# Two-layer modulated transformer trunk with latent attention and neighbourhood attention

A Trainium2 kernel in Tile, and a series of changes to it. Each change is traced through the code, then its result is given.

The kernel runs two layers over 256 context and 256 latent tokens: a modulated norm, latent (MLA) attention, neighbourhood attention with a positional bias, gated output projections and a squared-ReLU MLP. The projection weights are streamed through "raw" tiles and split into F32R hi and lo parts, and `mm3` adds three TensorE products per contraction block into one PSUM bank. PSUM is divided by tag: three single banks "psA", two "psC", one "psD", and one two-bank tile "psB" whose halves `ps("B")` hands out one by one or `psp` hands out together. ScalarE and VectorE evacuate the banks and run the softmaxes, GpSimd helps with the norms, while DMAs bring in weights and park `xT` and the gates in DRAM. Tile generates the semaphores and holds back a tile's first write until a slot of its tag is free.

## The inputs

The reference program's inputs, by name, type and shape:

~~~text
x: float32 [1, 256, 1024]
c: float32 [1, 1024]
ctx: float32 [1, 256, 1024]
c_ctx: float32 [1024]
w_ada: float32 [2, 1024, 6144]
b_ada: float32 [2, 6144]
g_attn: float32 [2, 1024]
w_in: float32 [2, 1024, 4640]
g_qa: float32 [2, 768]
w_uq: float32 [2, 768, 768]
g_kva: float32 [2, 256]
w_ukv: float32 [2, 256, 1024]
g_mla_q: float32 [2, 96]
g_mla_k: float32 [2, 96]
g_na_q: float32 [2, 64]
g_na_k: float32 [2, 64]
rpb: float32 [2, 8, 15, 31]
w_mla_o: float32 [2, 512, 1024]
w_na_o: float32 [2, 512, 1024]
w_out: float32 [2, 1024, 1024]
g_mlp: float32 [2, 1024]
w_ff1: float32 [2, 1024, 4096]
w_ff2: float32 [2, 4096, 1024]
~~~

## The kernel

This version passes the check below. Parts that the changes do not touch are left out, as marked.

~~~python
from contextlib import ExitStack, nullcontext
import concourse.bass as bass
import concourse.tile as tile
from concourse import mybir
from concourse._compat import with_exitstack
F32 = mybir.dt.float32
F32R = mybir.dt.float32r
AF = mybir.ActivationFunctionType
ALU = mybir.AluOpType
AX = mybir.AxisListType.X
D = 1024
KD = 8
DEPTH = 2
LC = 256
LX = 256
TT = LC + LX
GW = 64
ROWS = LX // GW
NH = 8
NOPE = 64
RD = 32
HD = 64
QK = NOPE + RD
QL = 768
KVL = 256
DFF = 4096
OFF_CQ = 2 * D
OFF_CKV = OFF_CQ + QL
OFF_KR = OFF_CKV + KVL
OFF_NA = OFF_KR + RD
RW = 31
RPB = 15 * RW
EPS = 1e-6
NRAW, NHL, NTMP = 5, 3, 5
NG0 = 6
CQ = ((0,1,2),(3,4,5),())
NSP = (4, 4, 4)
QSC = float(QK) ** -0.5
NSC = float(HD) ** -0.5
@with_exitstack
def trunk(ctx: ExitStack, tc, t):
    nc = tc.nc
    PSUM = bass.MemoryType.PSUM
    const = ctx.enter_context(tc.tile_pool(name="const", bufs=1))
    wp = ctx.enter_context(tc.tile_pool(name="w", bufs=1))
    act = ctx.enter_context(tc.tile_pool(name="act", bufs=1))
    sp = ctx.enter_context(tc.tile_pool(name="sp", bufs=1))
    pp = ctx.enter_context(tc.tile_pool(name="pp", bufs=1, space=PSUM))
    BANKS = {"A": 3, "C": 2, "D": 1}
    def ps(tag):
        if tag == "B":
            if not halves:
                t2 = psp()
                halves.extend((t2[:, 0], t2[:, 1]))
            return halves.pop(0)
        return pp.tile([128, 512], F32, tag="ps" + tag, name="ps" + tag, bufs=BANKS[tag])
    halves = []
    def psp():
        halves.clear()
        return pp.tile([128, 2, 512], F32, tag="psB", name="psB", bufs=1)
    cyc = [0]
    def psx():
        cyc[0] += 1
        return ps("ABACBAC"[cyc[0] % 7])
    ident = const.tile([128, 128], F32, name="ident")
    nc.sync.dma_start(out=ident, in_=t["ident"])
    rev = const.tile([128, 128], F32, name="rev")
    wmask = const.tile([128, GW], F32, name="wmask")
    ropec = const.tile([128, 2, 2, RD], F32, name="ropec")
    ropeq = const.tile([128, DEPTH, 2, 2, RD], F32, name="ropeq")
    gqr = const.tile([128, DEPTH, RD], F32, name="gqr")
    gkr = const.tile([128, DEPTH, RD], F32, name="gkr")
    gcm = const.tile([QK, DEPTH], F32, name="gcm")
    gcn = const.tile([128, DEPTH], F32, name="gcn")
    def bc(ap2d):
        return bass.AP(tensor=ap2d.tensor, offset=ap2d.offset, ap=[[0, 128]] + list(ap2d.ap))
    ones = const.tile([128, 4], F32, name="ones")
    nc.vector.memset(ones[:, 0:1], 1.0 / D)
# ... lines 79 to 81 left out
    mhalf = const.tile([128, 1], F32, name="mhalf")
    nc.vector.memset(mhalf, -0.5)
    NPR = 48 + 8 + 8 + 6 + 2
    prow = [const.tile([NPR, 128], F32, name=f"prow{l}") for l in range(DEPTH)]
    crow = const.tile([16, 128], F32, name="crow")
    pT = const.tile([128, DEPTH, NPR], F32, name="pT")
    cT = const.tile([128, 16], F32, name="cT")
    xT_d = tc.dram_tile([128, KD, TT], F32, name="xT_d")
    g_d = tc.dram_tile([128, 16, TT], F32, name="g_d")
    def mm3(out, sh, sl, mh, ml, first, last):
        nc.tensor.matmul(out, sh, mh, start=first, stop=False)
        nc.tensor.matmul(out, sh, ml, start=False, stop=False)
        nc.tensor.matmul(out, sl, mh, start=False, stop=last)
    def raw_tile():
        return wp.tile([128, 1024], F32, tag="raw", name="raw", bufs=NRAW)
    def hl_tile():
        hi = wp.tile([128, 1024], F32R, tag="whi", name="whi", bufs=NHL)
        lo = wp.tile([128, 1024], F32R, tag="wlo", name="wlo", bufs=NHL)
        return hi, lo
    def v3(tl, k, n):
        return tl[:, : k * n].rearrange("p (k n) -> p k n", k=k)
    def wraw(w, k0, kc, c0, cols, alt=None):
        raw = v3(alt() if alt else raw_tile(), kc, cols)
        nc.sync.dma_start(
            out=raw,
            in_=w[k0 * 128:(k0 + kc) * 128, c0:c0 + cols].rearrange("(k p) f -> p k f", p=128),
        )
        return raw
    def wsplit(src, k, n):
        hi, lo = hl_tile()
        hi, lo = v3(hi, k, n), v3(lo, k, n)
        nc.scalar.activation(out=hi, in_=src, func=AF.Copy)
        nc.vector.tensor_tensor(out=lo, in0=src, in1=hi.bitcast(F32), op=ALU.subtract)
        return hi, lo
    def proj_a(w, k0, kc, f0, nf, moves, cols, evac, bank=None):
        mh, ml = moves
        N = cols.stop - cols.start
        per = 8 // kc
        for f in range(0, nf, per):
            raw = wraw(w, k0, kc, (f0 + f) * 128, per * 128)
            h, lo = wsplit(raw, kc, per * 128)
            for j in range(per):
                fs = slice(j * 128, (j + 1) * 128)
                o = (ps(bank[(f + j) % len(bank)]) if bank else psx())[:, :N]
                for k in range(kc):
                    mm3(o, h[:, k, fs], lo[:, k, fs], mh(k)[:, cols], ml(k)[:, cols], k == 0, k == kc - 1)
# ... lines 128 to 131 left out
    def step(n=1):
        while n and side:
            if next(side[0], side) is side:
                side.pop(0)
            else:
                n -= 1
    def rsqrt(dst, src):
        n = 1
        for d in src.shape[1:]:
            n *= d
        e = mhalf[:, 0:1].to_broadcast([128, n])
        return nc.gpsimd.tensor_tensor(out=dst, in0=src, in1=e, op=ALU.pow)
    silu = const.tile([128, KD, 32], F32, name="silu")
    modT = [const.tile([128, 48, 2], F32, name=f"modT{l}") for l in range(DEPTH)]
    A1 = [const.tile([128, KD, 2], F32, name=f"A1_{l}") for l in range(DEPTH)]
    A2 = [const.tile([128, KD, 2], F32, name=f"A2_{l}") for l in range(DEPTH)]
    G1 = [const.tile([128, KD, 2], F32, name=f"G1_{l}") for l in range(DEPTH)]
    def mod_use(l, j, f, n, m):
        if j in (1, 4):
            go = 48 if j == 1 else 56
            A = (A1 if j == 1 else A2)[l]
            nc.vector.scalar_tensor_tensor(
                out=A[:, f:f + n, :], in0=m, scalar=1.0,
                in1=pT[:, l, go + f:go + f + n].unsqueeze(2).to_broadcast([128, n, 2]),
                op0=ALU.add, op1=ALU.mult)
        if j == 2:
            nc.vector.tensor_scalar(out=G1[l][:, f:f + n, :], in0=m, scalar1=0.5, scalar2=None, op0=ALU.mult)
    def ada_unit(l, j, f, bank="C", alt=None, defer=False, n=2):
        c0 = j * 8 + f
        o = ps(bank)
        for r in range(2):
            raw = wraw(t["w_ada"][l], r * 4, 4, c0 * 128, n * 128, alt)
            for g in range(4):
                k = r * 4 + g
                nc.tensor.matmul(
                    o[32 * g:32 * g + 32, :n * 128], silu[:, k], raw[:, g],
                    start=(r == 0), stop=(r == 1),
                    tile_position=(0, 32 * g),
                )
        s = sp.tile([128, 256], F32, tag="ada", name="ada", bufs=2)
# ... lines 172 to 188 left out
    def ada_side(parts, acc):
        for l, j in parts:
# ... lines 191 to 206 left out
            s = sp.tile([128, TT], F32, tag="tmp", name="ada", bufs=NTMP)
# ... lines 208 to 219 left out
    def r_tok(acc, T, col):
        nt = T // 128
        o = ps("D")
        for i in range(nt):
            nc.tensor.matmul(o[:, i:i + 1], acc[:, i * 128:(i + 1) * 128], ones[:, col:col + 1],
                             start=True, stop=True)
        ms = sp.tile([128, 4], F32, tag="ms", name="ms", bufs=2)
        nc.vector.tensor_scalar(out=ms[:, :nt], in0=o[:, :nt], scalar1=EPS, scalar2=None, op0=ALU.add)
        r = sp.tile([128, 4], F32, tag="rt", name="rt", bufs=4)
        rsqrt(r[:, :nt], ms[:, :nt])
        return r
    def r_bcast(r, T, bank="D"):
        o = ps(bank)
        for i in range(T // 128):
            nc.tensor.matmul(o[:, i * 128:(i + 1) * 128], r[:, i:i + 1].to_broadcast([128, 128]), ident,
                             start=True, stop=True)
        return o
    def sumsq(xT, T):
        acc = sp.tile([128, TT], F32, tag="acc", name="acc", bufs=2)
        for k in range(KD):
            sq = sp.tile([128, TT], F32, tag="tmp", name="sq", bufs=NTMP)
            if k == 0:
                nc.scalar.activation(out=acc[:, :T], in_=xT[:, k, :], func=AF.Square)
            else:
                nc.scalar.activation(out=sq[:, :T], in_=xT[:, k, :], func=AF.Square)
                nc.vector.tensor_tensor(out=acc[:, :T], in0=acc[:, :T], in1=sq[:, :T], op=ALU.add)
        return acc
    def norm_apply(k, xT, R, A, SH, hh, hl, streams):
        T = streams[-1][1].stop
        u = sp.tile([128, TT], F32, tag="tmp", name="u", bufs=NTMP)
        for s, c in streams:
            nc.vector.scalar_tensor_tensor(out=u[:, c], in0=xT[:, k, c], scalar=A[:, k, s:s + 1],
                                           in1=R[:, c], op0=ALU.mult, op1=ALU.mult)
        for s, c in streams:
            nc.scalar.activation(out=hh[:, k, c], in_=u[:, c], func=AF.Identity, bias=SH[:, k, s:s + 1])
        for s, c in streams:
            nc.vector.scalar_tensor_tensor(out=hl[:, k, c], in0=u[:, c], scalar=SH[:, k, s:s + 1],
                                           in1=hh[:, k, c].bitcast(F32), op0=ALU.add, op1=ALU.subtract)
    def atile(tag, T=TT, dt=F32R, n=8):
        a = act.tile([128, 4096], dt, tag=tag, name=tag, bufs=2 if tag in "hG" else 1)
        return a[:, :n * T].rearrange("p (k n) -> p k n", k=n)
    def load_rows(l, eng):
        o = 0
        for src, n in ((t["b_ada"][l], 48), (t["g_attn"][l], 8), (t["g_mlp"][l], 8), (t["g_qa"][l], 6),
                       (t["g_kva"][l], 2)):
            eng.dma_start(out=prow[l][o:o + n, :], in_=src.rearrange("(r q) -> r q", q=128))
            o += n
    def rows_t(l):
        o = ps("D")
        nc.tensor.transpose(o[:, :NPR], prow[l], ident[:NPR, :NPR])
        nc.vector.tensor_copy(pT[:, l, :], o[:, :NPR])
    warm = const.tile([128, 1], F32, name="warm")
    nc.scalar.activation(out=warm, in_=mhalf, func=AF.Exp)
    nc.sync.dma_start(out=crow[0:8, :], in_=t["c"][0].rearrange("(r q) -> r q", q=128))
    nc.sync.dma_start(out=crow[8:16, :], in_=t["c_ctx"].rearrange("(r q) -> r q", q=128))
    pre_ctx = ExitStack()
    xpool = pre_ctx.enter_context(tc.tile_pool(name="pre", bufs=1))
    xT = xpool.tile([128, KD, TT], F32, name="xT")
    gcm2 = xpool.tile([NOPE, DEPTH], F32, name="gcm2")
    gcn2 = xpool.tile([128, DEPTH], F32, name="gcn2")
    xrow = act.tile([128, 4096], F32, tag="G", name="xrow", bufs=2).rearrange("p (i d) -> p i d", i=4)
    for i in range(4):
        src = t["ctx"] if i < 2 else t["x"]
        nc.sync.dma_start(out=xrow[:, i], in_=src[0, (i % 2) * 128:(i % 2 + 1) * 128, :])
    load_rows(0, nc.scalar)
    o = ps("D")
    nc.tensor.transpose(o[:, :16], crow, ident[:16, :16])
    nc.vector.tensor_copy(cT, o[:, :16])
    nc.vector.memset(silu, 0.0)
    e = const.tile([128, 16], F32, name="e")
# ... lines 290 to 292 left out
    for z in range(2):
        cs = slice(8 - 8 * z, 16 - 8 * z)
        nc.vector.tensor_tensor(out=silu[:, :, z], in0=cT[:, cs], in1=e[:, cs], op=ALU.mult)
    rows_t(0)
    def late_consts():
# ... lines 298 to 307 left out
        dma(out=wmask, in_=t["wmask"])
        load_rows(1, nc.gpsimd)
        keep, v = tc.keep_in_program_order, nc.vector
        keep(v.memset(gcm[NOPE:QK, :], 1.0))
        keep(v.tensor_scalar(out=gqr, in0=gqr, scalar1=QSC, scalar2=None, op0=ALU.mult))
        keep(v.scalar_tensor_tensor(out=gcm[0:NOPE], in0=gcm[0:NOPE], scalar=QSC, in1=gcm2, op0=ALU.mult, op1=ALU.mult))
        keep(v.scalar_tensor_tensor(out=gcn, in0=gcn, scalar=NSC, in1=gcn2, op0=ALU.mult, op1=ALU.mult))
        for l in range(DEPTH):
            keep(v.tensor_tensor(out=ropeq[:, l].rearrange("p a b d -> p (a b) d"),
                                 in0=ropec.rearrange("p a b d -> p (a b) d"),
                                 in1=gqr[:, l, :].unsqueeze(1).to_broadcast([128, 4, RD]), op=ALU.mult))
    def load_xT(k):
        o = ps("AAABBABA"[k])
        for i in range(4):
            nc.tensor.transpose(o[:, i * 128:(i + 1) * 128], xrow[:, i, k * 128:(k + 1) * 128], ident)
        if k % 2:
            nc.vector.tensor_copy(xT[:, k, :], o)
        else:
            nc.scalar.activation(out=xT[:, k, :], in_=o, func=AF.Copy)
    for k in range(KD):
        load_xT(k)
    ss0 = const.tile([128, 4], F32, name="ss0")
    for i in range(4):
        junk = xpool.tile([128, D], F32, tag="junk", name="junk", bufs=1)
        nc.scalar.activation(out=junk, in_=xrow[:, i], func=AF.Square, accum_out=ss0[:, i:i + 1])
    nc.vector.tensor_scalar(out=ss0, in0=ss0, scalar1=1.0 / D, scalar2=EPS, op0=ALU.mult, op1=ALU.add)
    r0 = sp.tile([128, 4], F32, tag="rt", name="rt", bufs=4)
    r0_ins = rsqrt(r0, ss0)
    R0p = r_bcast(r0, TT, "A")
    R0 = sp.tile([128, TT], F32, tag="acc", name="R0", bufs=2)
    nc.vector.tensor_copy(R0, R0p)
    spare = act.tile([128, 6144], F32, tag="M", name="spare", bufs=1).rearrange("p (i n) -> p i n", i=6)
    nalt = [0]
    def alt():
        nalt[0] += 1
        return spare[:, nalt[0] % 6]
    both = [(0, slice(0, LC)), (1, slice(LC, TT))]
    fill = []
    def filler(n, bank="C"):
        flush()
        for _ in range(min(n, len(fill))):
            ada_unit(*fill.pop(0), bank, None, True)
    def rms_x(xT, T, n):
        n = min(n, len(fill))
        left = list(range(6))
        if n:
            sp_ = act.tile([128, 6144], F32, tag="M", name="spare", bufs=1).rearrange("p (i n) -> p i n", i=6)
        done = [0]
        def unit():
            pend = list(ada_late)
            ada_late.clear()
            if done[0] < n:
                done[0] += 1
                ada_unit(*fill.pop(0), "C", lambda: sp_[:, left.pop(0)] if left else raw_tile(), True)
            for p in pend:
                p()
        acc = sumsq(xT, T)
        unit()
        unit()
        r = r_tok(acc, T, 0)
        unit()
        R = r_bcast(r, T)
        unit()
        unit()
        return R
    def flush():
        while ada_late:
            ada_late.pop(0)()
    for l in range(DEPTH):
        last = l == DEPTH - 1
        c_lat = slice(LC, TT)
        c_all = slice(0, TT)
        c_q = c_lat if last else c_all
        TQ = c_q.stop - c_q.start
        q0 = c_q.start // 128
        nq = TQ // 128
        w_in = t["w_in"][l]
        SH1, SH2, GT2 = modT[l][:, 0:8, :], modT[l][:, 24:32, :], modT[l][:, 40:48, :]
        if l == 0:
            R = R0
        else:
            R = rms_x(xT, TT, NSP[2])
        hh, hl = atile("h"), atile("h")
        halves.clear()
        cqp = [ps("A"), ps("A"), ps("A"), ps("B"), ps("B"), ps("C") if l else ps("C")]
        groups = ((0, 1), (1, 1), (2, 2), (4, 2), (6, 2)) if l == 0 else ((0, 2), (2, 2), (4, 2), (6, 2))
        def ada2(gi):
            if l == 0 and gi < len(groups):
                k, n = groups[gi]
                ada_unit(0, 1, k, "C", alt, n=n)
                ada_unit(0, 0, k, "D", alt, n=n)
        ada2(0)
        for gi, (k0, n) in enumerate(groups):
            ks = range(k0, k0 + n)
            raws = [wraw(w_in, k, 1, OFF_CQ, QL) for k in ks]
            ada2(gi + 1)
            for k, raw in zip(ks, raws):
                norm_apply(k, xT, R, A1[l], SH1, hh, hl, both)
                wh, wl = wsplit(raw, 1, QL)
                for f in range(6):
                    fs = slice(f * 128, (f + 1) * 128)
                    mm3(cqp[f][:, :TQ], wh[:, 0, fs], wl[:, 0, fs], hh[:, k, c_q], hl[:, k, c_q],
                        k == 0, k == KD - 1)
        if l == 0:
            fill += [(1, j, f) for j in (4,3,5) for f in range(0, 8, 2)]
        if l == 0:
            with tc.issue_after(r0_ins.ins):
                late_consts()
        nc.sync.dma_start(out=xT_d, in_=xT)
        pre_ctx.close()
        ap_ctx = ExitStack()
        ap = ap_ctx.enter_context(tc.tile_pool(name=f"attn{l}", bufs=1))
        ch, cl = atile("G"), atile("G")
        def lat_evac(f, g, src, cols, acc, first):
            n = cols.stop - cols.start
            sq = acc if first else sp.tile([128, TT], F32, tag="tmp", name="sq", bufs=NTMP)
            nc.scalar.activation(out=sq[:, :n], in_=src, func=AF.Square)
            if not first:
                nc.vector.tensor_tensor(out=acc[:, :n], in0=acc[:, :n], in1=sq[:, :n], op=ALU.add)
            nc.scalar.activation(out=ch[:, f, cols], in_=src, func=AF.Copy, scale=g)
            nc.vector.scalar_tensor_tensor(out=cl[:, f, cols], in0=src, scalar=g,
                                           in1=ch[:, f, cols].bitcast(F32), op0=ALU.mult, op1=ALU.subtract)
        acck = sp.tile([128, TT], F32, tag="acc", name="acck", bufs=2)
        def ckv_evac(f, o):
            lat_evac(6 + f, pT[:, l, 70 + f:71 + f], o, c_all, acck, f == 0)
        mqk = act.tile([128, 6144], F32, tag="M", name="mqk", bufs=1)
        mqk = mqk.rearrange("p (t h d) -> p t h d", t=8, h=NH)
        mq, mk = mqk[:, 0:4], mqk[:, 4:8]
        mv = ap.tile([128, 4, NH, HD], F32, tag="v", name="mv", bufs=1)
        kr = ap.tile([128, 4, RD], F32, tag="kr", name="kr", bufs=1)
        krs = ap.tile([128, 4], F32, tag="krs", name="krs", bufs=1)
        def proj_b(load, nk, act_h, act_l, toks, N, evac):
            tiles = [load(i) for i in range(nk)]
            total = sum(len(x[2]) for x in tiles)
            for p0 in range(0, len(toks), 2):
                pair = toks[p0:p0 + 2]
                outs = [ps("A")[:, :N] for _ in pair]
                n = 0
                for wh, wl, ks in tiles:
                    for j, k in enumerate(ks):
                        for o, tk in zip(outs, pair):
                            cs = slice(tk * 128, (tk + 1) * 128)
                            mm3(o, act_h(k)[:, cs], act_l(k)[:, cs], wh[:, j], wl[:, j], n == 0, n == total - 1)
                        n += 1
                for o, tk in zip(outs, pair):
                    evac(tk, o)
        H = lambda k: hh[:, k]
        Lo = lambda k: hl[:, k]
        def loader(w, k0, c0, W, kper, kc):
            def f(i):
                raw = wraw(w, k0 + i * kper, kper, c0, W)
                h, lo = wsplit(raw, kper, W)
                return h, lo, list(range(i * kper, (i + 1) * kper))
            return f
        def small(tag, n=8, bufs=4):
            return sp.tile([128, n], F32, tag=tag, name=tag, bufs=bufs)
        def sqt():
            return sp.tile([128, TT], F32, tag="tmp", name="sq", bufs=NTMP)
        def head_ss(dst, src, n, dim, scale=1.0):
            sq = sqt()[:, :n * dim].rearrange("p (h d) -> p h d", h=n)
            nc.scalar.activation(out=sq, in_=src, func=AF.Square, scale=scale)
            nc.vector.tensor_reduce(out=dst, in_=sq, op=ALU.add, axis=AX)
        def fin_r(dst, ss, dim):
            nc.gpsimd.tensor_scalar(out=ss, in0=ss, scalar1=1.0 / dim, scalar2=EPS, op0=ALU.mult, op1=ALU.add)
            rsqrt(dst, ss)
        def hstat(name):
            return ap.tile([128, 4, NH], F32, name=name)
        def rope(z, tab, lt, n):
            a = sp.tile([128, 256], F32, tag="ro", name="ro", bufs=2)[:, :n * RD].rearrange("p (h d) -> p h d", h=n)
            b = sp.tile([128, 256], F32, tag="ro", name="ro", bufs=2)[:, :n * RD].rearrange("p (h d) -> p h d", h=n)
            cs = tab[:, lt, 0, :].unsqueeze(1).to_broadcast([128, n, RD])
            sn = tab[:, lt, 1, :].unsqueeze(1).to_broadcast([128, n, RD])
            nc.gpsimd.tensor_tensor(out=a, in0=z, in1=cs, op=ALU.mult)
            nc.gpsimd.tensor_tensor(out=b, in0=z, in1=sn, op=ALU.mult)
            for half in range(2):
# ... lines 483 to 487 left out
        def kr_evac(_, o):
            z = sp.tile([128, TT], F32, tag="tmp", name="krT", bufs=NTMP)
            nc.scalar.activation(out=z[:RD, :], in_=o[:RD, :], func=AF.Copy)
            krT.append(z)
        krT = []
        def kr_tok():
            z = krT[0]
            o2 = ps("D")
            for tk in range(4):
                nc.tensor.transpose(o2[:, tk * RD:(tk + 1) * RD], z[:RD, tk * 128:(tk + 1) * 128], ident[:RD, :RD])
# ... lines 498 to 505 left out
        accq = sp.tile([128, TT], F32, tag="acc", name="accq", bufs=2)
        def ckv_kr_evac(f, o):
            for q in CQ[f]:
                lat_evac(q, pT[:, l, 64 + q:65 + q], cqp[q][:, :TQ], c_q, accq, q == CQ[0][0])
            (ckv_evac if f < 2 else kr_evac)(f, o)
# ... lines 511 to 513 left out
        def gate_evac(f, o):
            g = sp.tile([128, TT], F32, tag="tmp", name="g", bufs=NTMP)
            nc.scalar.activation(out=g[:, :TQ], in_=o, func=AF.Tanh, scale=0.5)
            nc.scalar.dma_start(out=g_d[:, f, :TQ], in_=g[:, :TQ])
        ngate = [0]
        def gates(n, bank="A"):
            for _ in range(n):
                f = ngate[0]
                proj_a(w_in, 0, KD, f, 1, (H, Lo), c_q, lambda _, o: gate_evac(f, o), bank)
                ngate[0] += 1
        qrs, krr, krz = hstat("qrs"), hstat("krr"), hstat("krz")
        def q_stat(tk):
            fin_r(qrs[:, tk, :], qrs[:, tk, :], QK)
            nc.gpsimd.tensor_scalar(out=qrs[:, tk, :], in0=qrs[:, tk, :], scalar1=rq[:, tk - q0:tk - q0 + 1],
                                    scalar2=0.0, op0=ALU.mult, op1=ALU.add)
        def q_fin(tk):
            z = mq[:, tk, :, NOPE:QK]
            if tk >= 2:
                rope(z, ropeq[:, l], tk - 2, NH)
            else:
                nc.gpsimd.tensor_tensor(out=z, in0=z, in1=gqr[:, l, :].unsqueeze(1).to_broadcast([128, NH, RD]),
                                        op=ALU.mult)
        def k_stat(tk):
            ss = krr[:, tk, :]
            nc.gpsimd.tensor_scalar(out=ss, in0=ss, scalar1=krs[:, tk:tk + 1], scalar2=0.0, op0=ALU.add, op1=ALU.add)
            fin_r(krr[:, tk, :], ss, QK)
            nc.gpsimd.tensor_scalar(out=krz[:, tk, :], in0=krr[:, tk, :], scalar1=rk[:, tk:tk + 1], scalar2=0.0,
                                    op0=ALU.mult, op1=ALU.add)
        for h0, n in ((0, 3), (3, 3), (6, 2)):
            def evac(tk, o):
                dst = mq[:, tk, h0:h0 + n, :]
                nc.scalar.activation(out=dst, in_=o.rearrange("p (h d) -> p h d", h=n), func=AF.Copy)
                head_ss(qrs[:, tk, h0:h0 + n], dst, n, QK, rq[:, tk - q0:tk - q0 + 1])
                if h0 == 6:
                    q_stat(tk)
# ... lines 549 to 553 left out
            def evac(tk, o):
                hs = slice(hf * 4, (hf + 1) * 4)
                src = o.rearrange("p (h d) -> p h d", h=4)
                rs = rk[:, tk:tk + 1]
                dst = mk[:, tk, hs, 0:NOPE]
                nc.vector.tensor_copy(dst, src[:, :, 0:NOPE])
                nc.scalar.activation(out=mv[:, tk, hs, :], in_=src[:, :, NOPE:128], func=AF.Copy, scale=rs)
                head_ss(krr[:, tk, hs], dst, 4, NOPE, rs)
                if hf == 1:
                    k_stat(tk)
            proj_b(loader(t["w_ukv"][l], 0, hf * 512, 512, 2, 1), 1, lambda k: ch[:, 6 + k], lambda k: cl[:, 6 + k],
                   [0, 1, 2, 3], 512, evac)
        def k_fin(tk):
            z = mk[:, tk, :, 0:NOPE]
            nc.gpsimd.tensor_tensor(out=z, in0=z, in1=krz[:, tk, :].unsqueeze(2).to_broadcast([128, NH, NOPE]),
                                    op=ALU.mult)
            nc.gpsimd.tensor_tensor(out=mk[:, tk, :, NOPE:QK], in0=kr[:, tk, :].unsqueeze(1).to_broadcast([128, NH, RD]),
                                    in1=krr[:, tk, :].unsqueeze(2).to_broadcast([128, NH, RD]), op=ALU.mult)
# ... lines 572 to 576 left out
        def qk_tile():
            return ap.tile([128, 512], F32R, tag="qk", name="qk", bufs=8)
        def split_ps(hi, lo, src, g=None):
            if g is None:
                nc.scalar.activation(out=hi, in_=src, func=AF.Copy)
                nc.vector.tensor_tensor(out=lo, in0=src, in1=hi.bitcast(F32), op=ALU.subtract)
            else:
                nc.scalar.activation(out=hi, in_=src, func=AF.Copy, scale=g)
                nc.vector.scalar_tensor_tensor(out=lo, in0=src, scalar=g, in1=hi.bitcast(F32),
                                               op0=ALU.mult, op1=ALU.subtract)
        def prep_mla(h):
            o = ps("C")
            for tk in range(q0, 4):
                nc.tensor.transpose(o[:QK, tk * 128:(tk + 1) * 128], mq[:, tk, h, :], ident)
            qh, ql = qk_tile(), qk_tile()
            split_ps(qh[:QK, c_q], ql[:QK, c_q], o[:QK, c_q], gcm[:, l:l + 1])
            o = ps("C")
            for tk in range(4):
                nc.tensor.transpose(o[:QK, tk * 128:(tk + 1) * 128], mk[:, tk, h, :], ident)
            kh, kl = qk_tile(), qk_tile()
            split_ps(kh[:QK, :], kl[:QK, :], o[:QK, :])
            return qh, ql, kh, kl, h
        def score_mla(o, p, tk, K):
            qh, ql, kh, kl, _ = p
            cs = slice(tk * 128, (tk + 1) * 128)
            mm3(o, qh[:QK, cs], ql[:QK, cs], kh[:QK, :K], kl[:QK, :K], True, True)
        def prep_na(hp):
            cs = slice(2 * hp * HD, (2 * hp + 2) * HD)
            o = ps("C")
            for tk in range(q0, 4):
                nc.tensor.transpose(o[:, tk * 128:(tk + 1) * 128], nqk[:, tk, cs], rev if tk >= 2 else ident)
            qh, ql = qk_tile(), qk_tile()
            split_ps(qh[:, c_q], ql[:, c_q], o[:, c_q], gcn[:, l:l + 1])
            o = ps("C")
            for tk in range(4):
                nc.tensor.transpose(o[:, tk * 128:(tk + 1) * 128], nqk[:, 4 + tk, cs], ident)
            kh, kl = qk_tile(), qk_tile()
            split_ps(kh, kl, o)
            biases = []
            for h in (2 * hp, 2 * hp + 1):
                bias = ap.tile([128, 2, ROWS, GW], F32, tag="bias", name="bias", bufs=4)
                for row in range(ROWS):
                    src = bass.AP(tensor=t["rpb"].tensor, offset=(l * NH + h) * RPB + (7 - row) * RW + 15 - (GW - 1),
                                  ap=[[1, GW], [RW, ROWS], [1, GW]])
                    pr = (row % 2) * 64
                    nc.sync.dma_start(out=bias[pr:pr + 64, row // 2], in_=src)
                nc.gpsimd.tensor_tensor(out=bias.rearrange("p a i j -> p (a i) j"),
                                        in0=bias.rearrange("p a i j -> p (a i) j"),
                                        in1=wmask.unsqueeze(1).to_broadcast([128, 2 * ROWS, GW]), op=ALU.add)
                biases.append(bias)
            return qh, ql, kh, kl, biases
        def softmax(o, K, sc=None):
            nm = small("nm", 1)
            nc.vector.tensor_reduce(out=nm, in_=o, op=ALU.max, axis=AX, negate=True)
            pt = ap.tile([128, TT], F32, tag="P", name="P", bufs=4)
            s = small("sm", 1)
            if sc is not None:
                nm2 = small("nm2", 1)
                nc.vector.tensor_tensor(out=nm2, in0=nm, in1=sc, op=ALU.mult)
                nm = nm2
            nc.scalar.activation(out=pt[:, :K], in_=o, func=AF.Exp, bias=nm, scale=1.0 if sc is None else sc,
                                 accum_out=s)
            ri = small("ri", 1)
            nc.vector.reciprocal(out=ri, in_=s)
            nc.vector.tensor_scalar(out=pt[:, :K], in0=pt[:, :K], scalar1=ri, scalar2=None, op0=ALU.mult)
            return pt
        def flip(P, K, perm):
            out = []
            for kp in range(K // 256):
                o = ps("C")
                for kt in range(2):
                    for i, pt in enumerate(P):
                        nc.tensor.transpose(o[:, kt * 256 + i * 128:kt * 256 + (i + 1) * 128],
                                            pt[:, (kp * 2 + kt) * 128:(kp * 2 + kt + 1) * 128], perm if K == TT else ident)
                pT_ = ap.tile([128, 2, 256], F32, tag="PT", name="PT", bufs=4)
                if kp == 0:
                    nc.scalar.activation(out=pT_, in_=o.rearrange("p (a n) -> p a n", a=2), func=AF.Copy)
                else:
                    nc.vector.tensor_copy(pT_, o.rearrange("p (a n) -> p a n", a=2))
                out.append(pT_)
            return out
        groups = ([] if last else [([0, 1], LC, 0)]) + [([2, 3], TT, 1)]
        def mix(yo, st, K, vsel, hp, ta, tb):
            oc = slice(st * 256, (st + 1) * 256)
            nkt = K // 128
            for kt in range(nkt):
                def av(z, tr):
                    return nc.tensor.matmul(
                        yo[z * 64:(z + 1) * 64, oc], vsel(kt, 2 * hp + z), tr[kt // 2][:, kt % 2, :],
                        start=kt == 0, stop=kt == nkt - 1, tile_position=(0, z * 64))
                first = av(1, tb)
                with tc.issue_after(first.ins):
                    av(0, ta)
        def attend_mla(vsel, ev):
            nxt = prep_mla(0)
            for hp in range(NH // 2):
                pa = nxt
                pb = prep_mla(2 * hp + 1)
                yo = ps("D")
                def soft(p, toks, K):
                    P = []
                    pb_ = psp()
                    for i, tk in enumerate(toks):
                        score_mla(pb_[:, i, :K], p, tk, K)
                    for i, tk in enumerate(toks):
                        P.append(softmax(pb_[:, i, :K], K, qrs[:, tk, p[4]:p[4] + 1]))
                    return flip(P, K, ident)
                for gi, (toks, K, st) in enumerate(groups):
                    ta = soft(pa, toks, K)
                    if gi == len(groups) - 1 and hp < NH // 2 - 1:
                        nxt = prep_mla(2 * hp + 2)
                    tb = soft(pb, toks, K)
                    mix(yo, st, K, vsel, hp, ta, tb)
                ev(hp, yo[:, c_q])
        def attend_na(vsel, ev):
            nxt = prep_na(0)
            for hp in range(NH // 2):
                qh, ql, kh, kl, biases = nxt
                yo = ps("D")
                def scores(os, tk, K):
                    cs = slice(tk * 128, (tk + 1) * 128)
                    for n, (q_, k_) in enumerate(((qh, kl), (ql, kh), (qh, kh))):
                        for z in range(2):
                            zs = slice(z * HD, (z + 1) * HD)
                            with tc.high_priority(2000) if n or z else nullcontext():
                                mm = nc.tensor.matmul(os[z], q_[zs, cs], k_[zs, :K], start=n == 0, stop=n == 2)
                            if n or z:
                                tc.keep_in_program_order(mm)
                for gi, (toks, K, st) in enumerate(groups):
                    P = [[], []]
                    if K == LC:
                        banks = psp()
                        for i, tk in enumerate(toks):
                            os = [banks[:, z, i * LC:(i + 1) * LC] for z in range(2)]
                            scores(os, tk, K)
                        for i, tk in enumerate(toks):
                            for z in range(2):
                                P[z].append(softmax(banks[:, z, i * LC:(i + 1) * LC], K))
                    else:
                        for tk in toks:
                            os = psp()
                            os = [os[:, z] for z in range(2)]
                            scores(os, tk, K)
                            for z in range(2):
                                b = biases[z][:, tk - 2].rearrange("p i j -> p (i j)")
                                nc.vector.tensor_tensor(out=os[z][:, LC:TT], in0=os[z][:, LC:TT], in1=b, op=ALU.add)
                                P[z].append(softmax(os[z], K))
                    if gi == len(groups) - 1 and hp < NH // 2 - 1:
                        nxt = prep_na(hp + 1)
                    ta, tb = (flip(p, K, rev) for p in P)
                    mix(yo, st, K, vsel, hp, ta, tb)
                ev(hp, yo[:, c_q])
        yv = act.tile([128, 4096], F32, tag="G", name="yv", bufs=2)
        y1 = yv[:, :2048].rearrange("p (k n) -> p k n", k=4)
        nv = yv[:, 2048:].rearrange("p (t n) -> p t n", t=4)
        def ev_y1(hp, o):
            nc.scalar.activation(out=y1[:, hp, c_q], in_=o, func=AF.Copy)
        attend_mla(lambda kt, h: mv[:, kt, h, :], ev_y1)
        nqk = act.tile([128, 4096], F32, tag="G", name="nqk", bufs=2).rearrange("p (t n) -> p t n", t=8)
        nrs = ap.tile([128, 8, NH], F32, name="nrs")
        def chunk_na(part, half, toks):
            def evac(tk, o):
                cs = slice(half * 256, (half + 1) * 256)
                if part == 2:
                    nc.scalar.activation(out=nv[:, tk, cs], in_=o, func=AF.Copy)
                    return
                i = 4 * part + tk
                nc.scalar.activation(out=nqk[:, i, cs], in_=o, func=AF.Copy)
                head_ss(nrs[:, i, half * 4:half * 4 + 4], nqk[:, i, cs].rearrange("p (h d) -> p h d", h=4), 4, HD)
                if half == 1:
                    fin_r(nrs[:, i, :], nrs[:, i, :], HD)
                    z = nqk[:, i, :].rearrange("p (h d) -> p h d", h=NH)
                    nc.gpsimd.tensor_tensor(out=z, in0=z, in1=nrs[:, i, :].unsqueeze(2).to_broadcast([128, NH, HD]),
                                            op=ALU.mult)
            proj_b(loader(w_in, 0, OFF_NA + part * 512 + half * 256, 256, 4, 8), 2, H, Lo, toks, 256, evac)
            if (part, half) in ((0, 1), (2, 0), (2, 1)):
                step(2)
        if l == 0:
            side.append(ada_side(((0, 2), (0, 4)), lambda: ap.tile([128, 2, D], F32, tag="v", name="ada", bufs=1)))
        for part in (1, 0, 2):
            for half in range(2):
                chunk_na(part, half, list(range(q0, 4)) if part == 0 else [0, 1, 2, 3])
        ym = act.tile([128, 6144], F32R, tag="M", name="ym", bufs=1).rearrange("p (z k n) -> p z k n", z=3, k=4)
        nc.scalar.activation(out=ym[:, 2, :, c_q], in_=y1[:, :, c_q], func=AF.Copy)
        def ev_y2(hp, o):
            nc.scalar.activation(out=ym[:, 0, hp, c_q], in_=o, func=AF.Copy)
            nc.vector.tensor_tensor(out=ym[:, 1, hp, c_q], in0=o, in1=ym[:, 0, hp, c_q].bitcast(F32), op=ALU.subtract)
# ... lines 764 to 766 left out
        ap_ctx.close()
        po_ctx = ExitStack()
        po = po_ctx.enter_context(tc.tile_pool(name=f"post{l}", bufs=1))
        xT = po.tile([128, KD, TQ], F32, name="xT")
        gh, gl = atile("h", TQ), atile("h", TQ)
        y1l = po.tile([128, 4096], F32R, tag="fl", name="y1l", bufs=1)[:, :2048].rearrange("p (k n) -> p k n", k=4)
# ... lines 773 to 777 left out
        if l == 0:
            acc1 = lambda: po.tile([128, 2, D], F32, tag="ada", name="ada", bufs=1)
            side.append(ada_side(((0, 3), (0, 5)), acc1))
        for f in range(0, 8, 2):
            if f == 4:
                nc.scalar.dma_start(out=xT, in_=xT_d[:, :, c_q])
            wab = [wsplit(wraw(w_, 0, 4, f * 128, 256), 4, 256) for w_ in (wa, wb)]
            for j in range(2):
                zs = [None, None]
                fs = slice(j * 128, (j + 1) * 128)
                g2 = po.tile([128, 2, TT], F32, tag="g2", name="g2", bufs=2)
                nc.scalar.dma_start(out=g2[:, :, :TQ], in_=g_d[:, f + j:f + j + 9:8, :TQ])
                for b in (0, 1):
                    (h, lo), (yh, yl) = wab[b], ys[b]
                    o = psx()[:, :TQ]
                    for k in range(4):
                        mm3(o, h[:, k, fs], lo[:, k, fs], yh(k), yl(k), k == 0, k == 3)
                    zs[b] = o
                for b in range(2):
                    nc.vector.scalar_tensor_tensor(out=g2[:, b, :TQ], in0=g2[:, b, :TQ], scalar=1.0, in1=zs[b],
                                                   op0=ALU.add, op1=ALU.mult)
                eng = nc.vector if f + j >= 6 else nc.gpsimd
                m = sp.tile([128, TT], F32, tag="tmp", name="m", bufs=NTMP)
                eng.tensor_tensor(out=m[:, :TQ], in0=g2[:, 0, :TQ], in1=g2[:, 1, :TQ], op=ALU.add)
# ... lines 802 to 804 left out
                step()
        streams = [(1, slice(0, LX))] if last else both
        loc = slice(0, TQ)
        def res_add(gate):
            def f_(f, o):
                for s, c in streams:
                    nc.vector.scalar_tensor_tensor(out=xT[:, f, c], in0=o[:, c], scalar=gate[:, f, s:s + 1],
                                                   in1=xT[:, f, c], op0=ALU.mult, op1=ALU.add)
            return f_
# ... lines 814 to 816 left out
        R = rms_x(xT, TQ, NSP[l])
# ... lines 818 to 820 left out
        def ff1(g):
            if g % 2 == 1:
                ah, al = atile("h", TQ), atile("h", TQ)
            else:
                ah = act.tile([128, 4096], F32R, tag="M", name="fa", bufs=1)[:, :8 * TQ].rearrange("p (k n) -> p k n", k=8)
                al = po.tile([128, 4096], F32R, tag="fl", name="fl", bufs=1)[:, :8 * TQ].rearrange("p (k n) -> p k n", k=8)
            def ev(f, o):
                r = sp.tile([128, TT], F32, tag="tmp", name="r", bufs=NTMP)
                nc.scalar.activation(out=r[:, :TQ], in_=o, func=AF.Relu)
                s = sp.tile([128, TT], F32, tag="tmp", name="s", bufs=NTMP)
                nc.vector.tensor_tensor(out=s[:, :TQ], in0=r[:, :TQ], in1=r[:, :TQ], op=ALU.mult)
                nc.scalar.activation(out=ah[:, f, :], in_=s[:, :TQ], func=AF.Copy)
                nc.gpsimd.tensor_tensor(out=al[:, f, :], in0=s[:, :TQ], in1=ah[:, f, :].bitcast(F32), op=ALU.subtract)
            proj_a(t["w_ff1"][l], 0, KD, g * 8, 8, (lambda k: mh[:, k], lambda k: ml[:, k]), loc, ev)
            return ah, al
        if last:
            xo = [po.tile([128, D], F32, tag="xo", name="xo", bufs=2) for _ in range(2)]
        def emit_out(f):
            o = ps("C")
            for i in range(2):
                nc.tensor.transpose(o[:, i * 128:(i + 1) * 128], xT[:, f, i * 128:(i + 1) * 128], ident)
            for i in range(2):
                nc.vector.tensor_copy(xo[i][:, f * 128:(f + 1) * 128], o[:, i * 128:(i + 1) * 128])
                if f % 4 == 3:
                    cs = slice((f - 3) * 128, (f + 1) * 128)
                    (nc.sync, nc.scalar)[i].dma_start(out=t["out"][0, i * 128:(i + 1) * 128, cs], in_=xo[i][:, cs])
        def ff2(g, a):
            add = res_add(GT2)
            def ev(f, o):
                add(f, o)
                if last and g == 3 and f:
                    emit_out(f - 1)
            proj_a(t["w_ff2"][l], g * 8, 8, 0, 8, (lambda k: a[0][:, k], lambda k: a[1][:, k]), loc, ev)
            if last and g == 3:
                emit_out(KD - 1)
# ... lines 856 to 867 left out
_INS = ["x", "c", "ctx", "c_ctx", "w_ada", "b_ada", "g_attn", "w_in", "g_qa", "w_uq", "g_kva", "w_ukv",
        "g_mla_q", "g_mla_k", "g_na_q", "g_na_k", "rpb", "w_mla_o", "w_na_o", "w_out", "g_mlp", "w_ff1", "w_ff2"]
def _consts():
# ... lines 871 to 877 left out
    C = np.concatenate([cr, cr, cc, cc], 1)
    S = np.concatenate([sr, -sr, sc, -sc], 1)
# ... lines 880 to 892 left out
def kernel(**inputs):
# ... lines 894 to 902 left out
    for name, a in src.items():
        arrays[f"in_{name}_dram"] = a
        t[name] = nc.dram_tensor(f"in_{name}_dram", a.shape, _mybir.dt.from_np(a.dtype), kind="ExternalInput").ap()
    t["out"] = nc.dram_tensor("out_0_dram", (1, LX, D), F32, kind="ExternalOutput").ap()
# ... lines 907 to 911 left out
~~~

## The check

Each version is built for the chip and then run in the instruction-level simulator with its race detector on. The run must end, and the outputs must be finite and agree with the reference within bounds. A version can fail by a data race (a PSUM bank conflict among them), a semaphore race, a deadlock, NaN or inf, wrong values, a read of memory that it has not written, or a refusal by the build. The simulator fills memory that was never written with NaN and refuses most reads of bytes that still belong to an earlier tile. Tile gives a tile its slot at its first write; tiles of one tag take their slots in the order in which the code first writes them, while other ready work may be reordered; a deadlock over slots is found when the kernel is built.

## Change 1, to the kernel above

~~~diff
--- before.py
+++ after.py
@@ -1,4 +1,4 @@
-from contextlib import ExitStack, nullcontext
+from contextlib import ExitStack
 import concourse.bass as bass
 import concourse.tile as tile
 from concourse import mybir
@@ -49,14 +49,11 @@
     BANKS = {"A": 3, "C": 2, "D": 1}
     def ps(tag):
         if tag == "B":
-            if not halves:
-                t2 = psp()
-                halves.extend((t2[:, 0], t2[:, 1]))
-            return halves.pop(0)
+            halves.append(psp() if len(halves) % 2 == 0 else halves[-1])
+            return halves[-1][:, (len(halves) - 1) % 2]
         return pp.tile([128, 512], F32, tag="ps" + tag, name="ps" + tag, bufs=BANKS[tag])
     halves = []
     def psp():
-        halves.clear()
         return pp.tile([128, 2, 512], F32, tag="psB", name="psB", bufs=1)
     cyc = [0]
     def psx():
@@ -695,11 +692,10 @@
                 yo = ps("D")
                 def scores(os, tk, K):
                     cs = slice(tk * 128, (tk + 1) * 128)
-                    for n, (q_, k_) in enumerate(((qh, kl), (ql, kh), (qh, kh))):
+                    for n, (q_, k_) in enumerate(((qh, kh), (qh, kl), (ql, kh))):
                         for z in range(2):
                             zs = slice(z * HD, (z + 1) * HD)
-                            with tc.high_priority(2000) if n or z else nullcontext():
-                                mm = nc.tensor.matmul(os[z], q_[zs, cs], k_[zs, :K], start=n == 0, stop=n == 2)
+                            mm = nc.tensor.matmul(os[z], q_[zs, cs], k_[zs, :K], start=n == 0, stop=n == 2)
                             if n or z:
                                 tc.keep_in_program_order(mm)
                 for gi, (toks, K, st) in enumerate(groups):
~~~

The change makes `ps("B")` pick halves by the length parity of `halves`, drops the clear inside `psp`, reorders the products in the `attend_na` scores and removes their raised priority. Two things are to be checked: whether every half that `ps("B")` returns belongs to the newest `psB` tile, and whether each token's accumulation in a shared bank finishes before the next token's `start` matmul there.

`load_xT` asks for "B" at k = 3, 4 and 6. At lengths 0, 1 and 2 of `halves` it gets both halves of one tile and half 0 of a second. `halves.clear()` before `cqp` resets the length to 0, so `cqp[3]` and `cqp[4]` share a third tile and the length is 2. The attention calls `psp()` directly and leaves the length even; `proj_b` takes "A", `flip` and the preps take "C". The first "B" of `psx` therefore opens a new tile, and the next one takes its other half. An odd rest is dropped at the next layer's clear.

With `K == LC` the tokens use columns 0–255 and 256–511 of the same bank. A start clears the written bits of its whole 2 KiB bank (the Trainium skill, PSUM page). Tile keeps accesses to one bank of one tile in code order, and matmuls complete in program order. Token 1's start thus follows token 0's three products, with or without raised priority. The reordered products still start at `n == 0` and stop at `n == 2`.

Verdict: it passes the check.

Result: the version passed the check.

## Change 2, to the kernel above

~~~diff
--- before.py
+++ after.py
@@ -1,4 +1,4 @@
-from contextlib import ExitStack, nullcontext
+from contextlib import ExitStack
 import concourse.bass as bass
 import concourse.tile as tile
 from concourse import mybir
@@ -61,7 +61,7 @@
     cyc = [0]
     def psx():
         cyc[0] += 1
-        return ps("ABACBAC"[cyc[0] % 7])
+        return ps("ABCBABC"[cyc[0] % 7])
     ident = const.tile([128, 128], F32, name="ident")
     nc.sync.dma_start(out=ident, in_=t["ident"])
     rev = const.tile([128, 128], F32, name="rev")
@@ -317,7 +317,7 @@
                                  in0=ropec.rearrange("p a b d -> p (a b) d"),
                                  in1=gqr[:, l, :].unsqueeze(1).to_broadcast([128, 4, RD]), op=ALU.mult))
     def load_xT(k):
-        o = ps("AAABBABA"[k])
+        o = ps("ABBABBAB"[k])
         for i in range(4):
             nc.tensor.transpose(o[:, i * 128:(i + 1) * 128], xrow[:, i, k * 128:(k + 1) * 128], ident)
         if k % 2:
@@ -695,27 +695,23 @@
                 yo = ps("D")
                 def scores(os, tk, K):
                     cs = slice(tk * 128, (tk + 1) * 128)
-                    for n, (q_, k_) in enumerate(((qh, kl), (ql, kh), (qh, kh))):
+                    for n, (q_, k_) in enumerate(((qh, kh), (qh, kl), (ql, kh))):
                         for z in range(2):
                             zs = slice(z * HD, (z + 1) * HD)
-                            with tc.high_priority(2000) if n or z else nullcontext():
-                                mm = nc.tensor.matmul(os[z], q_[zs, cs], k_[zs, :K], start=n == 0, stop=n == 2)
-                            if n or z:
-                                tc.keep_in_program_order(mm)
+                            nc.tensor.matmul(os[z], q_[zs, cs], k_[zs, :K], start=n == 0, stop=n == 2)
                 for gi, (toks, K, st) in enumerate(groups):
                     P = [[], []]
                     if K == LC:
-                        banks = psp()
+                        banks = [ps("B") for _ in range(2)]
                         for i, tk in enumerate(toks):
-                            os = [banks[:, z, i * LC:(i + 1) * LC] for z in range(2)]
+                            os = [b[:, i * LC:(i + 1) * LC] for b in banks]
                             scores(os, tk, K)
                         for i, tk in enumerate(toks):
                             for z in range(2):
-                                P[z].append(softmax(banks[:, z, i * LC:(i + 1) * LC], K))
+                                P[z].append(softmax(banks[z][:, i * LC:(i + 1) * LC], K))
                     else:
                         for tk in toks:
-                            os = psp()
-                            os = [os[:, z] for z in range(2)]
+                            os = [ps("B") for _ in range(2)]
                             scores(os, tk, K)
                             for z in range(2):
                                 b = biases[z][:, tk - 2].rearrange("p i j -> p (i j)")
~~~

The change alters the bank strings of `psx` and `load_xT`, takes `attend_na` score banks from `ps("B")` instead of `psp`, and reorders the score products without priority or program-order calls. Two things are to be checked: whether the second token's `start` matmul follows the first token's last matmul in each shared bank, and whether both `ps("B")` calls return halves of one `psB` tile.

With `K == LC` both tokens write the same two banks, in columns 0–255 and 256–511. By the PSUM page of the Trainium skill, a start clears the written bits of the whole bank, so a start between token 0's products would turn a later addition into an overwrite. Tile keeps accesses to one bank of one tile in code order, and this dependency needs no program-order call. `scores` writes three products per bank for token 0 before token 1's three, and TensorE completes matmuls in program order. Each start follows the last product before it.

Every `soft` calls `psp`, which clears `halves`. In `attend_na` the first `ps("B")` makes a tile and stores its two halves; the second pops the other half and empties the list. Both calls thus share one tile, for each token with `K == TT` as well. The new `load_xT` string asks for "B" five times and leaves one half, which `halves.clear()` drops before `cqp`. In the `psx` string no two neighbouring letters are both "B", so a new "psB" tile waits for matmuls and evacuations written earlier.

Verdict: it passes the check.

Result: the version passed the check.

## Change 3, on top of change 2

~~~diff
--- before.py
+++ after.py
@@ -1,4 +1,4 @@
-from contextlib import ExitStack
+from contextlib import ExitStack, nullcontext
 import concourse.bass as bass
 import concourse.tile as tile
 from concourse import mybir
@@ -46,18 +46,9 @@
     act = ctx.enter_context(tc.tile_pool(name="act", bufs=1))
     sp = ctx.enter_context(tc.tile_pool(name="sp", bufs=1))
     pp = ctx.enter_context(tc.tile_pool(name="pp", bufs=1, space=PSUM))
-    BANKS = {"A": 3, "C": 2, "D": 1}
+    BANKS = {"A": 2, "B": 3, "C": 2, "D": 1}
     def ps(tag):
-        if tag == "B":
-            if not halves:
-                t2 = psp()
-                halves.extend((t2[:, 0], t2[:, 1]))
-            return halves.pop(0)
         return pp.tile([128, 512], F32, tag="ps" + tag, name="ps" + tag, bufs=BANKS[tag])
-    halves = []
-    def psp():
-        halves.clear()
-        return pp.tile([128, 2, 512], F32, tag="psB", name="psB", bufs=1)
     cyc = [0]
     def psx():
         cyc[0] += 1
@@ -388,8 +379,7 @@
         else:
             R = rms_x(xT, TT, NSP[2])
         hh, hl = atile("h"), atile("h")
-        halves.clear()
-        cqp = [ps("A"), ps("A"), ps("A"), ps("B"), ps("B"), ps("C") if l else ps("C")]
+        cqp = [ps(b) for b in "AABBBC"]
         groups = ((0, 1), (1, 1), (2, 2), (4, 2), (6, 2)) if l == 0 else ((0, 2), (2, 2), (4, 2), (6, 2))
         def ada2(gi):
             if l == 0 and gi < len(groups):
@@ -675,11 +665,10 @@
                 yo = ps("D")
                 def soft(p, toks, K):
                     P = []
-                    pb_ = psp()
-                    for i, tk in enumerate(toks):
-                        score_mla(pb_[:, i, :K], p, tk, K)
-                    for i, tk in enumerate(toks):
-                        P.append(softmax(pb_[:, i, :K], K, qrs[:, tk, p[4]:p[4] + 1]))
+                    for tk in toks:
+                        o = ps("B")[:, :K]
+                        score_mla(o, p, tk, K)
+                        P.append(softmax(o, K, qrs[:, tk, p[4]:p[4] + 1]))
                     return flip(P, K, ident)
                 for gi, (toks, K, st) in enumerate(groups):
                     ta = soft(pa, toks, K)
~~~

The change replaces the paired `psB` tile with three single-bank `psB` slots, cuts `psA` to two, reassigns the `cqp` banks and lets `soft` take one bank per token. Two things are to be checked: whether two `psA` slots serve `cqp`, `gates` and `proj_b` without a circular wait, and whether three `psB` slots cover all "B" tiles of `cqp`, `soft` and `attend_na` live at once.

`cqp[0]` and `cqp[1]` fill both "psA" slots until `lat_evac` reads them. Those reads need the `k == KD - 1` matmuls and SBUF tiles, and no further "A" tile. `gates` opens one tile per block, an "A" tile by default, and `gate_evac` empties it. `proj_b` opens `outs` for a pair of tokens, which is exactly two tiles. Both `evac` calls copy them to SBUF before the next pair is written, and in the calls printed the weights take at most two of three "whi" slots. Each wait for "A" points to an evacuation written earlier.

The tags now take 2 + 3 + 2 + 1 = 8 banks, all of PSUM. `"AABBBC"` gives `cqp` three "B" tiles open until k = 7, against three slots. Each "B" tile of `load_xT` is freed by its own copy. `soft` uses one tile per token, two per call. `attend_na` opens two tiles for both tokens with `K == LC`, or two per token with `K == TT`. Their softmaxes free them without another "B" tile, so in the attention the third slot only lets the next token begin early.

Verdict: it passes the check.

Result: the version passed the check.

## Change 4, on top of change 1

~~~diff
--- before.py
+++ after.py
@@ -385,7 +385,6 @@
         else:
             R = rms_x(xT, TT, NSP[2])
         hh, hl = atile("h"), atile("h")
-        halves.clear()
         cqp = [ps("A"), ps("A"), ps("A"), ps("B"), ps("B"), ps("C") if l else ps("C")]
         groups = ((0, 1), (1, 1), (2, 2), (4, 2), (6, 2)) if l == 0 else ((0, 2), (2, 2), (4, 2), (6, 2))
         def ada2(gi):
~~~

The change removes the `halves.clear()` that precedes the allocation of `cqp` in each layer, so the parity of `halves` carries over from earlier `ps("B")` calls. Two things are to be checked: whether `cqp[3]` and `cqp[4]` are halves of one `psB` tile after the calls in `load_xT`, and whether in the second layer no returned half belongs to a tile that a later `psp` replaced.

`load_xT` calls `ps("B")` at k = 3, 4 and 6. The first two share one tile; the third, at length 2, opens a second tile, and the length becomes 3. `cqp[3]` meets this odd length and gets half 1 of the second tile. `cqp[4]` meets length 4 and gets half 0 of a third tile. Tag "psB" has `bufs=1`.

The third tile's first write is the k = 0 product for f = 4. It waits for the second tile, which is held until `lat_evac` reads `cqp[3]` after its k = 7 matmul. The "whi" tiles of k = 0, 1 and 2 fill all `NHL` = 3 slots, and each stays held while its f = 4 product waits. The split for k = 3 gets no slot, so `cqp[3]` never reaches k = 7. Behind it, the weights of k = 3 to 7 fill the five "raw" slots.

A second fault lies later: direct `psp()` tiles never enter `halves`, so an odd length lets a call after the attention return half of a replaced tile. The loop of the first layer is written earlier and blocks first.

Verdict: it deadlocks.

Result: the version deadlocked.

~~~text
DeadlockException: Deadlock detected!
Tile psB_210 (needed by I-307, InstMatmult from kernel.py::89) is waiting for a slot of tag 'psB' (without tag= or offset=, a tile's tag is its name) of pool 'pp' (bufs=1); all of that tag's slots are held by psB_173.
Tile whi_458 (needed by I-460, InstActivation from kernel.py::110) is waiting for a slot of tag 'whi' (without tag= or offset=, a tile's tag is its name) of pool 'w' (bufs=3); all of that tag's slots are held by whi_291, whi_359, whi_429.
Tile raw_676 (needed by I-677, InstDMACopy from kernel.py::102) is waiting for a slot of tag 'raw' (without tag= or offset=, a tile's tag is its name) of pool 'w' (bufs=5); all of that tag's slots are held by raw_383, raw_480, raw_482, raw_579, raw_581.
[cut]
~~~

## Change 5, to the kernel above

~~~diff
--- before.py
+++ after.py
@@ -388,8 +388,7 @@
         else:
             R = rms_x(xT, TT, NSP[2])
         hh, hl = atile("h"), atile("h")
-        halves.clear()
-        cqp = [ps("A"), ps("A"), ps("A"), ps("B"), ps("B"), ps("C") if l else ps("C")]
+        cqp = [ps(b) for b in "AABBBC"]
         groups = ((0, 1), (1, 1), (2, 2), (4, 2), (6, 2)) if l == 0 else ((0, 2), (2, 2), (4, 2), (6, 2))
         def ada2(gi):
             if l == 0 and gi < len(groups):
~~~

The change allocates `cqp` from two "A", three "B" and one "C" bank, and removes the `halves.clear()` before it. Two things are to be checked: whether the three "B" accumulators, open together until the last `k`, fit in the single two-bank `psB` slot, and whether any half that `load_xT` leaves in `halves` can serve `cqp` without blocking the first write of the next `psB` tile.

`"AABBBC"` makes `cqp[2]`, `cqp[3]` and `cqp[4]` "B" accumulators. Each starts at `k == 0`, stops at `k == KD - 1`, and is read only afterwards by `lat_evac`. A "psB" tile has two halves and the tag has `bufs=1`. Three halves open together need two tiles, which is four banks against the two of the only slot.

`load_xT` takes "B" at k = 3, 4 and 6, so its second tile leaves half 1 in `halves`. `cqp[2]` pops this half. `cqp[3]` finds the list empty and opens a third tile, which `cqp[4]` shares. The first write of the third tile is the f = 3 product of k = 0. It waits for the second tile, which `cqp[2]` holds until after k = 7.

The split weights of k = 0, 1 and 2 take the three "whi" slots and keep them, because their f = 3 and f = 4 products wait for that tile. The split for k = 3 gets no slot, so `cqp[2]` cannot reach k = 7 and the second tile is never released. Behind this the weights of k = 3 to 7 fill the five "raw" slots, and the next load waits too.

Verdict: it deadlocks.

Result: the version deadlocked.

~~~text
DeadlockException: Deadlock detected!
Tile psB_209 (needed by I-303, InstMatmult from kernel.py::92) is waiting for a slot of tag 'psB' (without tag= or offset=, a tile's tag is its name) of pool 'pp' (bufs=1); all of that tag's slots are held by psB_173.
Tile whi_457 (needed by I-459, InstActivation from kernel.py::113) is waiting for a slot of tag 'whi' (without tag= or offset=, a tile's tag is its name) of pool 'w' (bufs=3); all of that tag's slots are held by whi_290, whi_358, whi_428.
Tile raw_675 (needed by I-676, InstDMACopy from kernel.py::105) is waiting for a slot of tag 'raw' (without tag= or offset=, a tile's tag is its name) of pool 'w' (bufs=5); all of that tag's slots are held by raw_382, raw_479, raw_481, raw_578, raw_580.
[cut]
~~~
